# A change to a kernel

A Trainium2 kernel in Tile. Each change is traced through the code before it is run; then its result is given, and at the end why.

## The inputs

From the reference program:

~~~python
D_MODEL = 1024
BATCH = 1
SEQ = 128
DEPTH = 2
DEC_BATCH = 1
DEC_SEQ = 512
PAST_LEN = 128
GRID_W = 64
N_EVEN = (DEPTH + 1) // 2
N_ODD = DEPTH // 2
EPS = 1e-6
POOL_WIDTH = D_MODEL // 2
POOL_GROUPS = 4
POOL_GROUP_DIM = POOL_WIDTH // POOL_GROUPS
POOL_WINDOWS = (2, 4, 8, 16)
CONV_WIDTH = D_MODEL // 2
CONV_K = 3
EVEN_IN = POOL_WIDTH + 3 * CONV_WIDTH
EVEN_OUT = POOL_WIDTH + CONV_WIDTH
HEAD_DIM = 128
N_HEADS = D_MODEL // HEAD_DIM
N_KV_HEADS = N_HEADS // 4
QKV_WIDTH = (N_HEADS + 2 * N_KV_HEADS) * HEAD_DIM
Q_BLOCK = 128
ROPE_THETA = 10000.0
AXIS_DIM = HEAD_DIM // 2
D_FF = ((8 * D_MODEL // 3 + 255) // 256) * 256
kernel_name = "hybrid_pool_conv_gqa_diffusion_step"
_drawn_inputs = setup_inputs
def setup_inputs(seed: int = 0) -> dict:
    key = jax.random.key(seed)
    ks = jax.random.split(key, 24)
    nrm = lambda k, shape, s: jax.random.normal(k, shape, jnp.float32) * s
    return {
        "x_prompt": nrm(ks[0], (BATCH, SEQ, D_MODEL), 1.0),
        "x_sample": nrm(ks[1], (DEC_BATCH, DEC_SEQ, D_MODEL), 1.0),
        "cache_k": nrm(ks[2], (DEC_BATCH, N_ODD, PAST_LEN, N_KV_HEADS, HEAD_DIM), 1.0),
        "cache_v": nrm(ks[3], (DEC_BATCH, N_ODD, PAST_LEN, N_KV_HEADS, HEAD_DIM), 1.0),
        "c": nrm(ks[4], (DEC_BATCH, D_MODEL), 1.0),
        "c_ctx": nrm(ks[5], (D_MODEL,), 1.0),
        "w_ada": nrm(ks[6], (DEPTH, D_MODEL, 6 * D_MODEL), 0.5 * D_MODEL ** -0.5),
        "b_ada": nrm(ks[7], (DEPTH, 6 * D_MODEL), 0.02),
        "norm_g": 1.0 + nrm(ks[8], (DEPTH, 2, D_MODEL), 0.02),
        "w_in_even": nrm(ks[9], (N_EVEN, D_MODEL, EVEN_IN), D_MODEL ** -0.5),
        "pool_w": nrm(ks[10], (N_EVEN, POOL_GROUPS, POOL_GROUP_DIM, POOL_GROUP_DIM), POOL_GROUP_DIM ** -0.5),
        "pool_scale": 1.0 + nrm(ks[11], (N_EVEN, POOL_WIDTH), 0.02),
        "conv_w": nrm(ks[12], (N_EVEN, CONV_K, CONV_WIDTH), CONV_K ** -0.5),
        "conv_b": nrm(ks[13], (N_EVEN, CONV_WIDTH), 0.02),
        "w_out_even": nrm(ks[14], (N_EVEN, EVEN_OUT, D_MODEL), EVEN_OUT ** -0.5),
        "w_qkv": nrm(ks[15], (N_ODD, D_MODEL, QKV_WIDTH), D_MODEL ** -0.5),
        "q_gain": 1.0 + nrm(ks[16], (N_ODD, HEAD_DIM), 0.02),
        "k_gain": 1.0 + nrm(ks[17], (N_ODD, HEAD_DIM), 0.02),
        "w_o": nrm(ks[18], (N_ODD, N_HEADS * HEAD_DIM, D_MODEL), (N_HEADS * HEAD_DIM) ** -0.5),
        "w_ffn_in": nrm(ks[19], (DEPTH, D_MODEL, 2 * D_FF), D_MODEL ** -0.5),
        "w_ffn_out": nrm(ks[20], (DEPTH, D_FF, D_MODEL), D_FF ** -0.5),
        "final_g": 1.0 + nrm(ks[21], (D_MODEL,), 0.02),
    }
def setup_inputs(seed=0):
    import zlib
    import numpy as np
    out = dict(_drawn_inputs(seed))
    spreads = {}
    factors = {'cache_k': 8.0,
     'cache_v': 6.512,
     'pool_scale': 8.0,
     'conv_b': 8.0,
     'q_gain': 8.0,
     'k_gain': 8.189,
     'final_g': 7.473}
    for name, (base, spread) in spreads.items():
        noise = np.random.default_rng([zlib.crc32(name.encode()), seed]).standard_normal(out[name].shape)
        drawn = base * np.exp(spread * noise) if base else spread * noise
        out[name] = __import__('jax').numpy.asarray(drawn.astype(out[name].dtype))
    for name, factor in factors.items():
        out[name] = (out[name] * factor).astype(out[name].dtype)
    return out
~~~

## The kernel

This version passes the check below.

~~~python
from contextlib import ExitStack
import numpy as np
import concourse.bass as bass
import concourse.tile as tile
from concourse import mybir
from concourse._compat import with_exitstack
F32 = mybir.dt.float32
F32R = mybir.dt.float32r
AF = mybir.ActivationFunctionType
ALU = mybir.AluOpType
AX = mybir.AxisListType
P = 128
D = 1024
KB = D // P
CTX = 128
LAT = 512
T = CTX + LAT
HT = T // 2
TX = T + 2
DFF = 2816
FB = DFF // P
HEADS = 8
KVH = 2
EPS = 1e-6
SM = P**-0.5
WC = 256
GROUPS = ((0, 8), (8, 16), (16, 22))
WINDOWS = (2, 4, 8, 16)
PAD = 8
UL = PAD + CTX + PAD + LAT + PAD
S_C = 0
S_NG = 16
S_PS = 48
S_CW = 52
S_CB = 64
S_QG = 68
S_KG = 69
S_FG = 70
S_BA = 78
NS = S_BA + 96
C_ID = 0
C_SEL = 128
C_EDGE = 130
NC = C_EDGE + 4 * 32
@with_exitstack
def hybrid_step(
    ctx: ExitStack,
    tc: tile.TileContext,
    xT,
    crows,
    small,
    konst,
    rope,
    ckT,
    cv,
    wada0,
    wada,
    win,
    pw,
    wout,
    wqkv,
    wo,
    wfi,
    wfo,
    yT,
    nkT,
    nvT,
):
    nc = tc.nc
    V, S, G, PE = nc.vector, nc.scalar, nc.gpsimd, nc.tensor
    pers = ctx.enter_context(tc.tile_pool(name="pers", bufs=1))
    wpool = ctx.enter_context(tc.tile_pool(name="wpool", bufs=2))
    tpool = ctx.enter_context(tc.tile_pool(name="tpool", bufs=8))
    psum = ctx.enter_context(tc.tile_pool(name="psum", bufs=3, space=bass.MemoryType.PSUM))
    ps_turn = [0, 3]
    def ps_tile(name, at=None):
        if at is None:
            at = ps_turn[0] % ps_turn[1]
            ps_turn[0] += 1
        return psum.tile([P, 2, 512], F32, tag=f"mm{at}", bufs=1, name=name)
    def ps_small(name):
        return psum.tile([P, 512], F32, tag="one", bufs=2, name=name)
    def tmp(name):
        return tpool.tile([P, UL], F32, tag="t", name=name)
    x = pers.tile([P, KB, T], F32, name="x")
    bufA = (pers.tile([P, KB, TX], F32R, name="ah"), pers.tile([P, KB, TX], F32R, name="al"))
    bufB = (pers.tile([P, KB, TX], F32R, name="bh"), pers.tile([P, KB, TX], F32R, name="bl"))
    sm = pers.tile([P, NS], F32, name="sm")
    kc = pers.tile([P, NC], F32, name="kc")
    ones = pers.tile([P, P], F32, name="ones")
    onesr = pers.tile([P, P], F32R, name="onesr")
    epst = pers.tile([P, 1], F32, name="epst")
    mod = [pers.tile([P, 48, 2], F32, name=f"mod{l}") for l in range(2)]
    sc = {(l, n): pers.tile([P, KB, 2], F32, name=f"sc{l}{n}") for l in range(2) for n in range(2)}
    rstd = pers.tile([P, T], F32, name="rstd")
    silc = pers.tile([P, KB, 2], F32, name="silc")
    shr = pers.tile([P, KB, 4], F32R, name="shr")
    ident = kc[:, C_ID : C_ID + P]
    def edge(g):
        return kc[:, C_EDGE + 32 * g : C_EDGE + 32 * g + 32].rearrange("p (s e c) -> p s e c", s=2, e=2)
    SEG = ((0, 0, CTX), (1, CTX, T))
    THREE = ((0, 0), (0, 1), (1, 0))
    def halves(ap):
        return ap.rearrange("p (a b) -> p a b", a=2)
    def flat(ps):
        return ps.rearrange("p a b -> p (a b)")
    def pmain(ps):
        return ps[:, :, 0:HT]
    def bias(ev, cond):
        return ev[:, T + cond : T + cond + 1]
    def pair(dst, src, how=lambda a: a, eng=V):
        h, l = how(dst[0]), how(dst[1])
        S.activation(h, src, AF.Copy)
        eng.tensor_tensor(out=l, in0=src, in1=h.bitcast(F32), op=ALU.subtract)
    class Pipe:
        def __init__(self):
            self.due, self.now = [], 0
        def later(self, n, fn):
            self.due.append((self.now + n, fn))
        def run_due(self):
            ready = [f for d, f in self.due if d <= self.now]
            self.due = [(d, f) for d, f in self.due if d > self.now]
            for f in ready:
                f()
        def step(self, mm=None, post=None):
            self.now += 1
            if mm:
                mm()
            self.run_due()
            if post:
                post()
    pipe = Pipe()
    class Stream:
        eng = V
        def __init__(self, jobs):
            self.jobs, self.raw, self.parts = jobs, {}, {}
            self.loaded = self.done = self.at = 0
        def load(self, upto, cut=False):
            while self.loaded < min(upto, len(self.jobs)):
                src, name, _ = self.jobs[self.loaded]
                raw = wpool.tile([P] + list(src.shape[1:]), F32, tag="raw", name=f"raw_{name}")
                for h in range(2 if cut else 1):
                    part = slice(P * h, P * h + P) if cut else slice(None)
                    nc.sync.dma_start(raw[:, :, part], src[:, :, part])
                self.raw[self.loaded] = raw
                self.loaded += 1
        def split(self, upto, ahead=True):
            while self.done <= min(upto, 2 * len(self.jobs) - 1):
                i, half = divmod(self.done, 2)
                self.load(i + 1)
                name, view = self.jobs[i][1:]
                src = view(self.raw[i], half)
                self.parts[self.done] = tuple(
                    wpool.tile([P] + list(src.shape[1:]), F32R, tag=t, bufs=3, name=f"{t}_{name}_{half}") for t in ("wh", "wl")
                )
                pair(self.parts[self.done], src, eng=self.eng)
                if half and ahead:
                    self.load(i + 3)
                self.done += 1
        def next(self):
            p = self.at
            self.at += 1
            self.split(self.at)
            return self.parts.pop(p)
    def block_mm(ps, w, rhs, kn, ext=False, mcol=0, k0=0, ks=None):
        cols = slice(mcol * P, mcol * P + P)
        span = ((0, 0, HT), (1, HT, TX if ext else T))
        for k in ks or range(kn):
            for a, b in THREE:
                for h, lo, hi in span:
                    PE.matmul(
                        ps[:, h, 0 : hi - lo],
                        w[a][:, k, cols],
                        rhs[b][:, k0 + k, lo:hi],
                        start=k == 0 and a == b,
                        stop=k == kn - 1 and a == 1,
                    )
    def ada_pe(ch, acc, quarters):
        for q in quarters:
            raw = ada_raw.pop(0)
            for j in range(2):
                k = 2 * q + j
                PE.matmul(acc[0:2, :], silc[:, k, :], raw[:, j, :], start=k == 0, stop=k == KB - 1)
    def ada_row(ch, acc):
        row = tmp(f"row_{ch}")[0:2, 0:512]
        S.activation(row, acc[0:2, :], AF.Copy)
        return row
    def ada_turn(ch, row):
        ps = ps_small(f"adat_{ch}")
        for b in range(4):
            PE.matmul(
                ps[:, 2 * b : 2 * b + 2],
                row[:, b * P : b * P + P],
                kc[0:2, C_SEL : C_SEL + 2],
                start=True,
                stop=True,
            )
        ada_done(0, 4 * ch, ps[:, 0:8].rearrange("p (b c) -> p b c", c=2))
    class AdaDve:
        def __init__(self, jobs):
            self.todo = [(l, b0, n, b) for l, b0, n in jobs for b in range(n)]
            self.at, self.raw = 0, []
        def load(self):
            at = self.at + len(self.raw)
            if at < len(self.todo):
                raw = p1.tile([P, D], F32, tag="araw", bufs=6, name=f"rawa_{at}")
                nc.sync.dma_start(raw, wada[at])
                self.raw.append(raw)
        def run(self, rows, hold=True):
            for _ in range(rows):
                if self.at == len(self.todo):
                    return
                l, b0, n, b = self.todo[self.at]
                if not self.raw:
                    self.load()
                raw = self.raw.pop(0)
                self.at += 1
                if b == 0:
                    self.got = p1.tile([P, 8, 2, 2], F32, tag="got", bufs=2, name=f"got_{l}_{b0}")
                for c in range(2):
                    for q in range(2):
                        cols = slice(512 * q, 512 * q + 512)
                        op = V.tensor_tensor_reduce(
                            out=junk,
                            in0=raw[:, cols],
                            in1=silb[:, c, cols],
                            scale=1.0,
                            scalar=0.0,
                            op0=ALU.mult,
                            op1=ALU.add,
                            accum_out=self.got[:, b, c, q : q + 1],
                        )
                        if hold:
                            tc.keep_in_program_order(op)
                if b == n - 1:
                    two = self.got[:, 0:n]
                    V.tensor_tensor(out=two[:, :, :, 0], in0=two[:, :, :, 0], in1=two[:, :, :, 1], op=ALU.add)
                    ada_done(l, b0, two[:, :, :, 0])
                self.load()
    def ada_done(l, b0, got):
        n = got.shape[1]
        V.tensor_tensor(
            out=mod[l][:, b0 : b0 + n, :],
            in0=got,
            in1=sm[:, S_BA + 48 * l + b0 : S_BA + 48 * l + b0 + n, None].broadcast_to((P, n, 2)),
            op=ALU.add,
        )
        part, k0 = divmod(b0, 8)
        if part in (1, 4):
            g0 = S_NG + 8 * (2 * l + part // 3) + k0
            V.scalar_tensor_tensor(
                out=sc[l, part // 3][:, k0 : k0 + n, :],
                in0=mod[l][:, b0 : b0 + n, :],
                scalar=1.0,
                in1=sm[:, g0 : g0 + n, None].broadcast_to((P, n, 2)),
                op0=ALU.add,
                op1=ALU.mult,
            )
        known.add((l, part, k0 + n))
    known = set()
    class Norm:
        def __init__(self, name):
            self.name = name
            self.acc = tmp(f"ssq_{name}")
            self.n = 0
        def add(self, k, eng=None, cols=slice(0, T), pool_only=False):
            if pool_only and k > 1:
                sq = self.sq
            else:
                sq = self.sq = tmp(f"sq_{self.name}_{k}") if k else self.acc
            if pool_only:
                G.tensor_tensor(out=sq[:, cols], in0=x[:, k, cols], in1=x[:, k, cols], op=ALU.mult)
            else:
                S.activation(sq[:, cols], x[:, k, cols], AF.Square)
            if k:
                (eng or G).tensor_tensor(out=self.acc[:, cols], in0=self.acc[:, cols], in1=sq[:, cols], op=ALU.add)
        def finish(self, span=None, spare=7, eng=None):
            rsqrt_of(self.acc, rstd, self.name, 1, span, spare, eng)
    def log_exp_tables():
        tc.keep_in_program_order(S.preload_act_table_set("natural_log_exp_and_others"))
    def rsqrt_of(acc, out, name, f, span=None, spare=None, eng=None):
        if span is None:
            a, b, cut = 0, T, halves
            ps = ps_tile(f"ms_{name}")
            ms = pmain(ps)
            to = [(ps[:, h, 0:HT], h * HT, h * HT + HT) for h in range(2)]
        else:
            a, b = span
            cut = lambda t: t
            ms = ps_small(f"ms_{name}_{a}")[:, 0 : b - a]
            to = [(ms, a, b)]
        if spare is None:
            for p, lo, hi in to:
                PE.matmul(p, ones, acc[:, lo:hi], start=True, stop=True)
        else:
            pair(bufB, acc[:, a:b], lambda t: t[:, spare, a:b], eng or V)
            for i in range(2):
                for p, lo, hi in to:
                    PE.matmul(p, onesr, bufB[i][:, spare, lo:hi], start=i == 0, stop=i == 1)
        y, ac = tmp(f"y_{name}_{a}")[:, a:b], acc[:, a:b]
        S.activation(cut(y), ms, AF.Ln, bias=epst, scale=float(f))
        S.activation(y, y, AF.Exp, scale=-0.5)
        S.activation(ac, y, AF.Square)
        V.scalar_tensor_tensor(out=cut(ac), in0=ms, scalar=EPS / f, in1=cut(ac), op0=ALU.add, op1=ALU.mult)
        V.tensor_scalar(ac, ac, -0.5 * f, 1.5, op0=ALU.mult, op1=ALU.add)
        V.tensor_tensor(out=out[:, a:b], in0=y, in1=ac, op=ALU.mult)
    def prep(k, dst, l, n):
        assert (l, 3 * n + 1, 4 if (l, 3 * n + 1, 4) in known and k < 4 else 8) in known
        h, lo = dst
        s = sc[l, n]
        for c, a, b in SEG:
            S.activation(h[:, k, a:b], x[:, k, a:b], AF.Identity, scale=s[:, k, c : c + 1])
        for c, a, b in SEG:
            V.scalar_tensor_tensor(
                out=lo[:, k, a:b],
                in0=x[:, k, a:b],
                scalar=s[:, k, c : c + 1],
                in1=h[:, k, a:b].bitcast(F32),
                op0=ALU.mult,
                op1=ALU.subtract,
            )
    def prep_shift(dst, l, n):
        assert (l, 3 * n, 8) in known
        h, lo = dst
        sh = mod[l][:, 24 * n : 24 * n + 8, :]
        V.tensor_copy(h[:, :, T:TX], sh)
        V.tensor_tensor(out=lo[:, :, T:TX], in0=sh, in1=h[:, :, T:TX].bitcast(F32), op=ALU.subtract)
    def update(m, l, gate0, parts):
        assert (l, gate0 // 8, 8) in known
        for c, a, b, got in parts:
            xs = x[:, m, a:b]
            V.scalar_tensor_tensor(
                out=xs,
                in0=got[:, 0 : b - a],
                scalar=mod[l][:, gate0 + m, c : c + 1],
                in1=xs,
                op0=ALU.mult,
                op1=ALU.add,
            )
    def residual(ps, m, l, gate0):
        parts = ((0, 0, CTX, ps[:, 0]), (1, CTX, HT, ps[:, 0, CTX:]), (1, HT, T, ps[:, 1]))
        update(m, l, gate0, parts)
    def scaled_main(ps, name):
        ev = tmp(name)
        V.tensor_tensor(out=halves(ev[:, 0:T]), in0=pmain(ps), in1=halves(rstd), op=ALU.mult)
        return ev
    def scaled(ps, name):
        ev = scaled_main(ps, name)
        S.activation(ev[:, T:TX], ps[:, 1, HT : HT + 2], AF.Copy)
        return ev
    def shifted(ev):
        for c, a, b in SEG:
            S.activation(ev[:, a:b], ev[:, a:b], AF.Identity, bias=bias(ev, c))
        return ev
    def by_cols(raw, half):
        n = raw.shape[2] // 2
        return raw[:, :, half * n : half * n + n]
    def w_jobs():
        for t in range(8):
            yield win[t], f"in{t}", by_cols
        for t in range(4):
            yield wout[t], f"out{t}", by_cols
        for l in range(2):
            if l:
                for t in range(6):
                    yield wqkv[t], f"qkv{t}", by_cols
                for t in range(4):
                    yield wo[t], f"wo{t}", by_cols
            for gi, (f0, f1) in enumerate(GROUPS):
                for t in range(f0, f1):
                    yield wfi[l, t], f"fi{l}_{t}", by_cols
                for t in range(4):
                    yield wfo[l, t, :, f0:f1, :], f"fo{l}_{gi}_{t}", by_cols
    ws = Stream(list(w_jobs()))
    def project(name, rhs, kn, n, done, ext=False, each=None, start=0):
        for i in range(start, n):
            ps = ps_tile(f"{name}_{i}")
            w = ws.next()
            if each:
                each(i)
            pipe.step(lambda: block_mm(ps, w, rhs, kn, ext=ext), lambda: done(i, ps))
    def updater(l, gate0, nrm, then):
        def done(k, ps):
            residual(ps, k, l, gate0)
            prep(k, *then)
            nrm.add(k)
            if k == KB - 1:
                prep_shift(*then)
                log_exp_tables()
                pipe.later(1, lambda: [nrm.finish(span) for span in ((0, HT), (HT, T))])
        return done
    def ffn(l, xin, hid, each=None, last=None):
        def part_a(j, psa):
            ea = scaled(psa, f"ea{l}_{j}")
            for c, a, b in SEG:
                S.activation(ea[:, a:b], ea[:, a:b], AF.Silu, bias=bias(ea, c))
            return ea
        def part_b(j, ea, psb):
            eb = scaled(psb, f"eb{l}_{j}")
            for c, a, b in SEG:
                V.scalar_tensor_tensor(
                    out=ea[:, a:b], in0=eb[:, a:b], scalar=bias(eb, c), in1=ea[:, a:b], op0=ALU.add, op1=ALU.mult
                )
            pair(hid, ea[:, 0:T], lambda t: t[:, j, 0:T])
        for gi, (f0, f1) in enumerate(GROUPS):
            held = {}
            def in_done(i, ps):
                j, b = divmod(i, 2)
                if b:
                    part_b(j, held.pop(j), ps)
                else:
                    held[j] = part_a(j, ps)
            project(f"fi{l}_{gi}", xin, KB, 2 * (f1 - f0), in_done, ext=True, each=each)
            if gi < len(GROUPS) - 1:
                project(f"fo{l}_{gi}", hid, f1 - f0, KB, lambda k, ps: residual(ps, k, l, 40), each=each)
            else:
                last(f1 - f0)
    nc.sync.dma_start(sm, small)
    with tc.tile_pool(name="pool1", bufs=1) as p1:
        silb = p1.tile([P, 2, D], F32, tag="silb", name="silb")
        junk = p1.tile([P, 512], F32, tag="junk", name="junk")
        ada_raw = []
        def ada_load(ch):
            for q in range(4):
                raw = p1.tile([P, 2, 512], F32, tag="araw", bufs=6, name=f"raw_ada{ch}_{q}")
                nc.sync.dma_start(raw, wada0[(ch + 1) // 2 if ch < 3 else 2, q])
                ada_raw.append(raw)
        startup = ExitStack()
        startup.enter_context(tc.manual_schedule())
        ada = AdaDve(
            [(0, 4, 4)] + [(0, 8 * p, 8) for p in (2, 4, 3, 5)] + [(1, 8 * p, 8) for p in (1, 0, 2, 4, 3, 5)]
        )
        ada_load(2)
        nc.sync.dma_start(kc, konst)
        nc.sync.dma_start(x[:, 0:4, :], xT[:, 0:4, :])
        ada_load(3)
        ws.load(1, cut=True)
        nc.sync.dma_start(x[:, 4:8, :], xT[:, 4:8, :])
        nc.sync.dma_start(silb, crows[None].broadcast_to((P, 2, D)))
        ada.load()
        ada.load()
        ada_load(0)
        ws.load(2, cut=True)
        ada.load()
        ada.load()
        pwr = p1.tile([P, 512], F32, tag="pwr", name="pwr").rearrange("p (g c) -> p g c", g=4)
        nc.sync.dma_start(pwr, pw)
        ws.load(3)
        G.memset(ones, 1.0 / D)
        G.tensor_copy(onesr, ones)
        G.memset(epst, EPS)
        S.activation(silc, sm[:, S_C : S_C + 16].rearrange("p (k c) -> p k c", c=2), AF.Silu)
        nrm = Norm("a0")
        first = [ps_tile(f"pi_{m}") for m in range(3)]
        def first_mm(m, ks):
            block_mm(first[m], ws.parts[m], bufA, KB, ks=ks)
        acc = {ch: ps_small(f"adap_{ch}") for ch in (2, 3)}
        ada_pe(2, acc[2], range(4))
        row = ada_row(2, acc[2])
        ada_pe(3, acc[3], range(1))
        ada_turn(2, row)
        ada_pe(3, acc[3], range(1, 4))
        for k in range(4):
            nrm.add(k, pool_only=True)
        prep(0, bufA, 0, 0)
        prep(1, bufA, 0, 0)
        prep(2, bufA, 0, 0)
        ws.split(0, ahead=False)
        row = ada_row(3, acc[3])
        prep(3, bufA, 0, 0)
        ws.split(1, ahead=False)
        first_mm(0, range(0, 2))
        ada_turn(3, row)
        first_mm(0, range(2, 4))
        first_mm(1, range(4))
        for k in range(4, 8):
            prep(k, bufA, 0, 0)
        S.activation(silb, silb, AF.Silu)
        for k in range(4, 8):
            nrm.add(k)
        first_mm(0, range(4, 8))
        first_mm(1, range(4, 8))
        ada.run(2, hold=False)
        ws.split(2, ahead=False)
        ada.run(2, hold=False)
        S.preload_act_table_set("natural_log_exp_and_others")
        acc = ps_small("adap_0")
        ada_pe(0, acc, range(4))
        row = ada_row(0, acc)
        nrm.finish((0, HT), None)
        first_mm(2, range(0, 1))
        ada_turn(0, row)
        first_mm(2, range(1, 5))
        prep_shift(bufA, 0, 0)
        for b, t in enumerate(bufA):
            V.tensor_copy(shr[:, :, 2 * b : 2 * b + 2], t[:, :, T:TX].bitcast(F32))
        nrm.finish((HT, T), None)
        fev = [scaled_main(first[m], f"ev_{m}") for m in range(1)]
        def first_bias(m):
            pb = ps_small(f"fbias_{m}")
            for k in range(KB):
                for i in range(2):
                    PE.matmul(
                        pb[0:4, 0:P],
                        shr[:, k, :],
                        ws.parts[m][i][:, k, :],
                        start=k == 0 and i == 0,
                        stop=k == KB - 1 and i == 1,
                    )
            row = tmp(f"frow_{m}")[0:4, 0:P]
            S.activation(row, pb[0:4, 0:P], AF.Copy)
            return row
        def first_turn(m, row):
            pb = ps_small(f"fturn_{m}")
            PE.matmul(pb[:, 0:2], row, kc[0:4, C_SEL : C_SEL + 2], start=True, stop=True)
            S.activation(fev[m][:, T:TX], pb[:, 0:2], AF.Copy)
        first_mm(2, range(5, 6))
        row = first_bias(0)
        ws.split(3, ahead=False)
        fev.append(scaled_main(first[1], "ev_1"))
        first_mm(2, range(6, 8))
        fev.append(scaled_main(first[2], "ev_2"))
        pwp = tuple(t[:, KB - 1, 0:512].rearrange("p (g c) -> p g c", g=4) for t in bufB)
        pair(pwp, pwr)
        first_turn(0, row)
        rows = [first_bias(m) for m in (1, 2)]
        for m in (1, 2):
            first_turn(m, rows[m - 1])
        ws.split(4, ahead=False)
        startup.close()
        def seqs(pad):
            return ((0, pad, CTX), (1, 2 * pad + CTX, LAT))
        def ends(t, a, n, w):
            full = t[:, a : a + n]
            d = [list(v) for v in full.ap]
            return bass.AP(
                tensor=full.tensor,
                offset=full.offset,
                ap=[d[0], [d[-1][0] * (n - w), 2], [d[-1][0], w]],
            )
        def pool_branch(g, ev):
            up = tmp(f"up_{g}")
            for z in (0, PAD + CTX, 2 * PAD + T):
                G.memset(up[:, z : z + PAD], 0.0)
            for c, o, n in seqs(PAD):
                a = c * CTX
                S.activation(up[:, o : o + n], ev[:, a : a + n], AF.Identity, bias=bias(ev, c))
            w, cur, lo, hi = 1, up, 0, UL
            while w < WINDOWS[g]:
                nxt = tmp(f"s_{g}_{w}")
                q = w // 2
                lo, hi = (lo + 1, hi) if w == 1 else (lo + q, hi - q)
                back, on = (1, 0) if w == 1 else (q, q)
                G.tensor_tensor(
                    out=nxt[:, lo:hi], in0=cur[:, lo - back : hi - back], in1=cur[:, lo + on : hi + on], op=ALU.add
                )
                w, cur = 2 * w, nxt
            pipe.later(2, lambda: pool_mid(g, up, cur))
        def pool_mid(g, up, cur):
            pl = tmp(f"pl_{g}")
            for c, o, n in seqs(PAD):
                e = ends(cur, o, n, PAD)
                V.tensor_tensor(out=e, in0=e, in1=edge(g)[:, c], op=ALU.mult)
                V.scalar_tensor_tensor(
                    out=pl[:, c * CTX : c * CTX + n],
                    in0=cur[:, o : o + n],
                    scalar=1.0 / WINDOWS[g],
                    in1=up[:, o : o + n],
                    op0=ALU.mult,
                    op1=ALU.subtract,
                )
            plp = tuple(t[:, (5, 6, 4, 5)[g], 0:T] for t in bufB)
            pair(plp, pl[:, 0:T])
            pipe.later(3, lambda: pool_end(g, plp))
        def pool_end(g, plp):
            py = ps_tile(f"py_{g}")
            for a, b in THREE:
                for h in range(2):
                    PE.matmul(
                        py[:, h, 0:HT],
                        pwp[a][:, g, :],
                        plp[b][:, h * HT : h * HT + HT],
                        start=a == b,
                        stop=a == 1,
                    )
            s = sm[:, S_PS + g : S_PS + g + 1]
            S.activation(halves(bufB[0][:, g, 0:T]), pmain(py), AF.Identity, scale=s)
            V.scalar_tensor_tensor(
                out=halves(bufB[1][:, g, 0:T]),
                in0=pmain(py),
                scalar=s,
                in1=halves(bufB[0][:, g, 0:T].bitcast(F32)),
                op0=ALU.mult,
                op1=ALU.subtract,
            )
        ZL = T + 3
        def conv_sum(j, evc, evv):
            z = tmp(f"z_{j}")
            for o in (0, CTX + 1, ZL - 1):
                G.memset(z[:, o : o + 1], 0.0)
            if j < 3:
                shifted(evc)
            for c, o, n in seqs(1):
                a = c * CTX
                if j < 3:
                    G.tensor_tensor(
                        out=z[:, o : o + n], in0=evc[:, a : a + n], in1=evv[:, a : a + n], op=ALU.mult
                    )
                else:
                    V.scalar_tensor_tensor(
                        out=z[:, o : o + n],
                        in0=evc[:, a : a + n],
                        scalar=bias(evc, c),
                        in1=evv[:, a : a + n],
                        op0=ALU.add,
                        op1=ALU.mult,
                    )
            cvt = tmp(f"cv_{j}")
            def cw(i):
                return sm[:, S_CW + 4 * i + j : S_CW + 4 * i + j + 1]
            inner = slice(1, ZL - 1)
            S.activation(cvt[:, inner], z[:, inner], AF.Identity, scale=cw(1), bias=sm[:, S_CB + j : S_CB + j + 1])
            for i, d, t in ((0, -1, evc), (2, 1, evv)):
                zd = z[:, 1 + d : ZL - 1 + d]
                if j < 3:
                    S.activation(t[:, inner], zd, AF.Copy, scale=cw(i))
                    G.tensor_tensor(out=cvt[:, inner], in0=cvt[:, inner], in1=t[:, inner], op=ALU.add)
                else:
                    V.scalar_tensor_tensor(
                        out=cvt[:, inner], in0=zd, scalar=cw(i), in1=cvt[:, inner], op0=ALU.mult, op1=ALU.add
                    )
            return cvt
        def conv_gate(j, evb, cvt):
            y = evb
            for c, o, n in seqs(1):
                a = c * CTX
                V.scalar_tensor_tensor(
                    out=y[:, a : a + n],
                    in0=evb[:, a : a + n],
                    scalar=bias(evb, c),
                    in1=cvt[:, o : o + n],
                    op0=ALU.add,
                    op1=ALU.mult,
                )
            pair(bufB, y[:, 0:T], lambda t: t[:, 4 + j, 0:T])
        evs = {}
        def mixer_in(i, ev):
            if i < 4:
                return pool_branch(i, ev)
            j, what = divmod(i - 4, 3)
            if what == 0:
                evs["c"] = ev
            elif what == 1:
                evs["z"] = conv_sum(j, evs["c"], shifted(ev))
            else:
                cvt = evs["z"]
                if j < 3:
                    pipe.later(1, lambda: conv_gate(j, ev, cvt))
                else:
                    conv_gate(j, ev, cvt)
        for m in range(3):
            ws.next()
            pipe.step(None, lambda: mixer_in(m, fev[m]))
        project(
            "pi",
            bufA,
            KB,
            13,
            lambda i, ps: mixer_in(i + 3, scaled(ps, f"ev_{i + 3}")),
            ext=True,
            each=lambda i: ada.run(1 + (i < 7) - (i >= 11)),
        )
        out_done = updater(0, 16, Norm("a1"), (bufA, 0, 1))
        fps = [ps_tile(f"po_{m}") for m in range(2)]
        fw = []
        for m in range(2):
            fw.append(ws.next())
            ada.run(1)
            pipe.step(lambda: block_mm(fps[m], fw[m], bufB, KB, ks=range(KB - 1)))
        for m in range(2):
            pipe.step(lambda: block_mm(fps[m], fw[m], bufB, KB, ks=(KB - 1,)), lambda: out_done(m, fps[m]))
        project("po", bufB, KB, KB, out_done, each=lambda i: ada.run(1), start=2)
        def last0(kn):
            project("fo0_2", bufB, kn, KB, updater(0, 40, Norm("b0"), (bufA, 1, 0)), each=lambda i: ada.run(1))
        ffn(0, bufA, bufB, each=lambda i: ada.run(1), last=last0)
        assert ada.at == len(ada.todo)
    with tc.tile_pool(name="pool2", bufs=1) as p2:
        def pair_tile(shape, name):
            return tuple(p2.tile(shape, F32R, tag=name + t, name=name + t) for t in "hl")
        ropes = p2.tile([P, 2, LAT], F32, tag="rope", name="ropes")
        nc.sync.dma_start(ropes, rope)
        cosT, sinT = ropes[:, 0, :], ropes[:, 1, :]
        kt = pair_tile([P, KVH, P + LAT], "kt")
        kx = pair_tile([P, KVH, CTX], "kx")
        vt = pair_tile([P, KVH, 6 * P], "vt")
        rq = p2.tile([P, HEADS, 2, 5], F32, tag="rq", name="rq")
        for dst, srcd, nm in ((kt, ckT, "ck"), (vt, cv, "cv")):
            raw = tmp(f"raw_{nm}")
            rv = raw[:, 0 : KVH * P].rearrange("p (h c) -> p h c", h=KVH)
            nc.sync.dma_start(rv, srcd)
            pair(dst, rv, lambda a: a[:, :, 0:P])
        def swap(ev, name):
            rs = tmp(f"rs_{name}")
            q = P // 4
            for i, j in ((0, 1), (1, 0), (2, 3), (3, 2)):
                nc.sync.dma_start(rs[q * i : q * i + q, 0:LAT], ev[q * j : q * j + q, CTX:T])
            return rs
        def turned(ev, rs):
            V.tensor_tensor(out=rs[:, 0:LAT], in0=rs[:, 0:LAT], in1=sinT, op=ALU.mult)
            G.tensor_tensor(out=ev[:, CTX:T], in0=ev[:, CTX:T], in1=cosT, op=ALU.mult)
            V.tensor_tensor(out=ev[:, CTX:T], in0=ev[:, CTX:T], in1=rs[:, 0:LAT], op=ALU.add)
        held_k = []
        def k_head(i, ps):
            ev = shifted(scaled(ps, f"k_{i}"))
            sq = tmp(f"ksq_{i}")
            S.activation(sq[:, 0:T], ev[:, 0:T], AF.Square)
            held_k.append(lambda: k_mid(i, ev, sq))
        def k_mid(i, ev, sq):
            for span in ((0, HT), (HT, T)):
                rsqrt_of(sq, sq, f"k{i}", KB, span, 6 + i)
            V.scalar_tensor_tensor(
                out=ev[:, 0:T],
                in0=ev[:, 0:T],
                scalar=sm[:, S_KG : S_KG + 1],
                in1=sq[:, 0:T],
                op0=ALU.mult,
                op1=ALU.mult,
            )
            rs = swap(ev, f"k{i}")
            pipe.later(1, lambda: k_end(i, ev, rs))
        def k_end(i, ev, rs):
            turned(ev, rs)
            nc.sync.dma_start(nkT[:, i, :], ev[:, 0:CTX])
            pair(kx, ev[:, 0:CTX], lambda a: a[:, i, :])
            pair(kt, ev[:, CTX:T], lambda a: a[:, i, P : P + LAT])
        def v_end(j, ev):
            pt = ps_tile(f"vt_{j}")
            for b in range(5):
                PE.transpose(flat(pt)[:, b * P : b * P + P], ev[:, b * P : b * P + P], ident)
            pair(vt, flat(pt)[:, P : 5 * P], lambda a: a[:, j, P : 5 * P])
            pair(vt, flat(pt)[:, 0:P], lambda a: a[:, j, 5 * P : 6 * P])
        def q_head(h, ps):
            ev = scaled(ps, f"q_{h}")
            sq = tmp(f"qsq_{h}")
            gain = sm[:, S_QG : S_QG + 1]
            S.activation(ev[:, TX : TX + 2], ps[:, 1, HT : HT + 2], AF.Identity, scale=gain)
            def rest():
                for c, a, b in SEG:
                    S.activation(sq[:, a:b], ev[:, a:b], AF.Square, bias=bias(ev, c))
                for c, a, b in SEG:
                    S.activation(ev[:, a:b], ev[:, a:b], AF.Identity, scale=gain, bias=bias(ev, c + 2))
                rs = swap(ev, f"q{h}")
                pipe.later(1, lambda: q_mid(h, sq))
                pipe.later(2 if h > 2 else 1, lambda: q_end(h, ev, rs))
            if h > 2:
                pipe.later(0, rest)
            else:
                rest()
        def q_end(h, ev, rs):
            turned(ev, rs)
            pair(bufB, ev[:, 0:T], lambda t: t[:, h, 0:T])
        def q_mid(h, sq):
            pm = ps_small(f"qms_{h}")
            for b in range(5):
                PE.matmul(pm[:, b : b + 1], sq[:, b * P : b * P + P], ones[:, 0:1], start=True, stop=True)
            y, t = sq[:, 0:5], sq[:, 8:13]
            S.activation(y, pm[:, 0:5], AF.Ln, bias=epst, scale=float(KB))
            S.activation(y, y, AF.Exp, scale=-0.5)
            V.tensor_tensor(out=t, in0=y, in1=y, op=ALU.mult)
            V.scalar_tensor_tensor(out=t, in0=pm[:, 0:5], scalar=EPS / KB, in1=t, op0=ALU.add, op1=ALU.mult)
            V.tensor_scalar(t, t, -0.5 * KB, 1.5, op0=ALU.mult, op1=ALU.add)
            for i, f in enumerate((SM, -SM)):
                V.scalar_tensor_tensor(out=rq[:, h, i, :], in0=y, scalar=f, in1=t, op0=ALU.mult, op1=ALU.mult)
        def qkv_done(i, ps):
            if i < 2:
                k_head(i, ps)
            elif i < 4:
                ev = shifted(scaled(ps, f"v_{i - 2}"))
                nc.sync.dma_start(nvT[:, i - 2, :], ev[:, 0:CTX])
                pipe.later(1, lambda: v_end(i - 2, ev))
                held_k.pop(0)()
            else:
                q_head(i - 4, ps)
        project("pq", bufA, KB, 7, qkv_done, ext=True)
        def column(n, name):
            return p2.tile([P, 4], F32, tag="st", bufs=8, name=name)[:, 0:n]
        def pt_tile(name):
            return tuple(p2.tile([P, 5, 2 * P], F32R, tag=f"pt{t}", name=name + t) for t in "hl")
        def normalise(u, pe, su):
            if u % 2:
                V.tensor_scalar(pe, pe, su, None, op0=ALU.mult)
            else:
                S.activation(pe, pe, AF.Copy, scale=su)
        class CtxUnit:
            def __init__(self, kv):
                self.kv, self.nm, self.hs = kv, f"c{kv}", slice(4 * kv, 4 * kv + 4)
            def scores(self):
                self.ps = ps_small(f"sc_{self.nm}").rearrange("p (h s) -> p h s", h=4)
                for hh in range(4):
                    for n, (a, b) in enumerate(THREE):
                        PE.matmul(
                            self.ps[:, hh, :],
                            bufB[a][:, 4 * self.kv + hh, 0:CTX],
                            kx[b][:, self.kv, :],
                            start=n == 0,
                            stop=n == 2,
                        )
            def peak(self):
                mx = self.mx = column(4, f"mx_{self.nm}")
                V.tensor_reduce(out=mx, in_=self.ps, axis=AX.X, op=ALU.max)
                V.tensor_tensor(out=mx, in0=mx, in1=rq[:, self.hs, 1, 0], op=ALU.mult)
            def exps(self):
                self.pe = tmp(f"pe_{self.nm}")[:, 0:512].rearrange("p (h s) -> p h s", h=4)
                mx, self.su = self.mx, column(4, f"su_{self.nm}")
                for b in range(4):
                    S.activation(
                        self.pe[:, b, :],
                        self.ps[:, b, :],
                        AF.Exp,
                        bias=mx[:, b : b + 1],
                        scale=rq[:, 4 * self.kv + b, 0, 0:1],
                        accum_out=self.su[:, b : b + 1],
                    )
            def weights(self):
                V.reciprocal(self.su, self.su)
                V.tensor_tensor(
                    out=self.pe, in0=self.pe, in1=self.su[:, :, None].broadcast_to((P, 4, P)), op=ALU.mult
                )
            def turn(self):
                pt = ps_small(f"t_{self.nm}")
                for hh in range(4):
                    PE.transpose(pt[:, hh * P : hh * P + P], self.pe[:, hh, :], ident)
                self.turned = pt
            def keep(self):
                self.pt = pt_tile(f"pt_{self.nm}")
                pair(self.pt, self.turned, lambda a: flat(a)[:, 0:512])
            def values(self):
                po = ps_small(f"o_{self.nm}")
                for n, (a, b) in enumerate(THREE):
                    PE.matmul(
                        po, vt[a][:, self.kv, 5 * P : 6 * P], flat(self.pt[b])[:, 0:512], start=n == 0, stop=n == 2
                    )
                self.po = po
            def store(self):
                pair(bufB, self.po.rearrange("p (h s) -> p h s", h=4), lambda a: a[:, self.hs, 0:CTX])
        class LatUnit:
            pts = {}
            def __init__(self, h, qb):
                self.h, self.qb, self.kv, self.nm = h, qb, h // 4, f"{h}_{qb}"
                self.key = h, qb // 2
                if not qb % 2:
                    self.values = None
            def scores(self):
                self.ps = ps_tile(f"s_{self.nm}", 0)
                q0 = CTX + self.qb * P
                for n, (a, b) in enumerate(THREE):
                    for hf in range(2):
                        PE.matmul(
                            self.ps[:, hf, 0:HT],
                            bufB[a][:, self.h, q0 : q0 + P],
                            kt[b][:, self.kv, hf * HT : hf * HT + HT],
                            start=n == 0,
                            stop=n == 2,
                        )
            def peak(self):
                mx = self.mx = column(1, f"mx_{self.nm}")
                V.tensor_reduce(out=mx, in_=pmain(self.ps), axis=AX.XY, op=ALU.max)
                V.tensor_scalar(mx, mx, rq[:, self.h, 1, self.qb + 1 : self.qb + 2], None, op0=ALU.mult)
            def exps(self):
                self.pe = tmp(f"pe_{self.nm}")[:, 0:T]
                mx, self.su = self.mx, column(1, f"su_{self.nm}")
                at = slice(self.qb + 1, self.qb + 2)
                S.activation(
                    halves(self.pe),
                    pmain(self.ps),
                    AF.Exp,
                    bias=mx,
                    scale=rq[:, self.h, 0, at],
                    accum_out=self.su,
                )
            def weights(self):
                V.reciprocal(self.su, self.su)
                normalise(self.qb, self.pe, self.su)
            def turn(self):
                pt = self.turned = ps_tile(f"t_{self.nm}", 1)
                for s in range(5):
                    PE.transpose(flat(pt)[:, s * P : s * P + P], self.pe[:, s * P : s * P + P], ident)
            def keep(self):
                i = self.qb % 2
                if not i:
                    self.pts[self.key] = pt_tile(f"pt_{self.nm}")
                pair(
                    self.pts[self.key],
                    flat(self.turned)[:, 0:T].rearrange("p (s q) -> p s q", s=5),
                    lambda a: a[:, :, i * P : i * P + P],
                )
            def values(self):
                got = self.pts.pop(self.key)
                po = ps_small(f"o_{self.nm}")
                for s in range(5):
                    for n, (a, b) in enumerate(THREE):
                        PE.matmul(
                            po[:, 0 : 2 * P],
                            vt[a][:, self.kv, s * P : s * P + P],
                            got[b][:, s, :],
                            start=s == 0 and n == 0,
                            stop=s == 4 and n == 2,
                        )
                self.po = po
            def store(self):
                c0 = CTX + (self.qb - 1) * P
                pair(bufB, self.po[:, 0 : 2 * P], lambda t: t[:, self.h, c0 : c0 + 2 * P])
        units = []
        for kv in range(KVH):
            for h in range(4 * kv, 4 * kv + 4):
                if h % 4 == 3:
                    units.append(CtxUnit(kv))
                units += [LatUnit(h, qb) for qb in range(4)]
        def pieces(name, rhs, kn, todo, cuts, ext, done, share=1, k0=0):
            box = {}
            def piece(i, c):
                if c == 0:
                    if i % share == 0:
                        box["w"] = ws.next()
                    box["ps"] = ps_tile(f"{name}_{i}", 2)
                n = kn // cuts
                block_mm(box["ps"], box["w"], rhs, kn, ext, i % share, k0, range(c * n, c * n + n))
                if c == cuts - 1:
                    ps = box["ps"]
                    return lambda: done(i, ps)
            return [lambda i=i, c=c: piece(i, c) for i in todo for c in range(cuts)]
        fills = pieces("pq", bufA, KB, range(7, 12), KB, True, qkv_done)
        fills += pieces("wa", bufB, 4, range(KB), 4, False, lambda m, ps: residual(ps, m, 1, 16), share=2)
        W_UNIT, W_VALUES, W_PIECE = 10, 12, 6
        work = len(units) * W_UNIT + len(units) // 2 * W_VALUES + len(fills) * W_PIECE
        spent, posts, ws.eng = 0, [], G
        with ExitStack():
            for u, unit in enumerate(units):
                pipe.now += 1
                for f in posts:
                    f()
                posts = []
                unit.scores()
                last = units[u - 2] if u > 1 and units[u - 2].values else None
                if last:
                    last.values()
                if u:
                    units[u - 1].turn()
                unit.peak()
                unit.exps()
                if u:
                    units[u - 1].keep()
                unit.weights()
                spent += W_UNIT + (W_VALUES if last else 0)
                while fills and not posts and spent + W_PIECE / 2 <= work * (u + 1) / len(units):
                    posts = [f for f in (fills.pop(0)(),) if f]
                    spent += W_PIECE
                if last:
                    last.store()
                pipe.run_due()
        ws.eng = V
        while fills:
            posts.append(fills.pop(0)())
        for f in posts:
            if f:
                f()
        def turn(unit):
            unit.turn()
            unit.keep()
        def finish(unit):
            unit.values()
            unit.store()
        pipe.later(1, lambda: turn(units[-1]))
        pipe.later(2, lambda: finish(units[-1]))
        wpart = [ws.next()]
        fw = [ps_tile(f"wb_{m}") for m in range(2)]
        for m in range(2):
            pipe.step(lambda: block_mm(fw[m], wpart[0], bufB, 4, mcol=m, k0=4, ks=range(3)))
        assert not pipe.due
        out_done = updater(1, 16, Norm("b1"), (bufA, 1, 1))
        for m in range(2):
            pipe.step(lambda: block_mm(fw[m], wpart[0], bufB, 4, mcol=m, k0=4, ks=(3,)), lambda: out_done(m, fw[m]))
        for m in range(2, KB):
            if not m % 2:
                wpart[0] = ws.next()
            ps = ps_tile(f"wb_{m}")
            pipe.step(
                lambda: block_mm(ps, wpart[0], bufB, 4, mcol=m % 2, k0=4), lambda: out_done(m, ps)
            )
    def last1(kn):
        nrm = Norm("fin")
        def gain(k, cols=slice(0, T)):
            S.activation(x[:, k, cols], x[:, k, cols], AF.Copy, scale=sm[:, S_FG + k : S_FG + k + 1])
        def whole(k, ps):
            residual(ps, k, 1, 40)
            nrm.add(k)
            gain(k)
        def out(cols, step):
            for k in range(KB):
                xs = x[:, k, cols]
                (G if k % 3 == 1 else V).tensor_tensor(out=xs, in0=xs, in1=rstd[:, cols], op=ALU.mult)
                if k % step == step - 1:
                    ks = slice(k + 1 - step, k + 1)
                    nc.sync.dma_start(yT[:, ks, cols], x[:, ks, cols])
        project("fo1_2", bufB, kn, KB - 2, whole)
        log_exp_tables()
        w = [ws.next(), ws.next()]
        ps = [ps_tile(f"fo1_2_{m}") for m in (KB - 2, KB - 1)]
        spans = ((0, 3 * P), (3 * P, T))
        for h, (lo, hi) in enumerate(spans):
            cols = slice(lo, hi)
            for m in range(2):
                for k in range(kn):
                    for a, b in THREE:
                        PE.matmul(
                            ps[m][:, h, 0 : hi - lo],
                            w[m][a][:, k, :],
                            bufB[b][:, k, cols],
                            start=k == 0 and a == b,
                            stop=k == kn - 1 and a == 1,
                        )
                parts = [(c, max(a, lo), min(b, hi)) for c, a, b in SEG if a < hi and b > lo]
                update(KB - 2 + m, 1, 40, [(c, a, b, ps[m][:, h, a - lo :]) for c, a, b in parts])
                nrm.add(KB - 2 + m, V, cols)
            nrm.finish((lo, hi), None)
            for m in range(2):
                gain(KB - 2 + m, cols)
        for h, (lo, hi) in enumerate(spans):
            out(slice(lo, hi), 2)
    ffn(1, bufA, bufB, last=last1)
def _constants():
    k = np.zeros((P, NC), np.float32)
    k[:, C_ID : C_ID + P] = np.eye(P)
    k[0:4, C_SEL : C_SEL + 2] = [[1, 0], [0, 1], [1, 0], [0, 1]]
    for g, w in enumerate(WINDOWS):
        for s, n in enumerate((CTX, LAT)):
            at = np.r_[0:PAD, n - PAD : n]
            cnt = np.clip(at + w // 2, 0, n) - np.clip(at - w // 2, 0, n)
            c0 = C_EDGE + 32 * g + 16 * s
            k[:, c0 : c0 + 16] = (np.float32(w) / cnt.astype(np.float32))[None]
    return k
def _rope():
    inv = (10000.0 ** (-np.arange(0, P // 2, 2) / (P // 2))).astype(np.float32)
    t = np.arange(LAT)
    row, col = (t // 64).astype(np.float32), (t % 64).astype(np.float32)
    ang = np.concatenate([inv[:, None] * row] * 2 + [inv[:, None] * col] * 2, 0).astype(np.float64)
    sign = np.repeat([-1.0, 1.0, -1.0, 1.0], P // 4)[:, None]
    return np.ascontiguousarray(np.stack([np.cos(ang), sign * np.sin(ang)], 1).astype(np.float32))
def _rows(v):
    return np.asarray(v).reshape(-1, P).T
def _tiles(w, cols=WC):
    k, n = w.shape[0] // P, w.shape[1] // cols
    return np.ascontiguousarray(w.reshape(k, P, n, cols).transpose(2, 1, 0, 3))
def _blocks(w, order):
    return w.reshape(len(w), -1, P)[:, list(order)].reshape(len(w), -1)
_IN_ORDER = [0, 1, 2, 3] + [b + j for j in range(4) for b in (8, 12, 4)]
_FFN_ORDER = [b + j for j in range(FB) for b in (0, FB)]
_ADA_ORDER = [4, 5, 6, 7]
_ADA_ORDER += [8 * p + b for p in (2, 4, 3, 5, 7, 6, 8, 10, 9, 11) for b in range(8)]
_SHAPES = (
    ("yT", (P, KB, T)),
    ("nkT", (P, KVH, CTX)),
    ("nvT", (P, KVH, CTX)),
)
def kernel(**inputs):
    import concourse.bacc as bacc
    from concourse.bass_utils import run_bass_kernel_spmd
    i = {k: np.asarray(v) for k, v in inputs.items()}
    xx = np.concatenate([i["x_prompt"][0], i["x_sample"][0]], 0)
    cc = np.stack([i["c_ctx"].reshape(KB, P), i["c"][0].reshape(KB, P)], 1).reshape(-1)
    small = np.concatenate(
        [
            _rows(v)
            for v in (
                cc,
                i["norm_g"],
                i["pool_scale"],
                i["conv_w"],
                i["conv_b"],
                i["q_gain"],
                i["k_gain"],
                i["final_g"],
                i["b_ada"],
            )
        ],
        1,
    )
    assert small.shape == (P, NS)
    arrays = {
        "xT": xx.reshape(T, KB, P).transpose(2, 1, 0),
        "crows": np.stack([i["c_ctx"], i["c"][0]]),
        "small": small,
        "konst": _constants(),
        "rope": _rope(),
        "ckT": i["cache_k"][0, 0].transpose(2, 1, 0),
        "cv": i["cache_v"][0, 0],
        "wada0": i["w_ada"][0].reshape(4, 2, P, 12, 512)[:, :, :, [0, 2, 3]].transpose(3, 0, 2, 1, 4),
        "wada": i["w_ada"].transpose(0, 2, 1).reshape(96, P, D)[_ADA_ORDER],
        "win": _tiles(_blocks(i["w_in_even"][0], _IN_ORDER)),
        "pw": i["pool_w"][0].transpose(1, 0, 2),
        "wout": _tiles(i["w_out_even"][0]),
        "wqkv": _tiles(_blocks(i["w_qkv"][0], (8, 9, 10, 11, 0, 1, 2, 3, 4, 5, 6, 7))),
        "wo": np.concatenate([_tiles(i["w_o"][0][g * 512 : g * 512 + 512], 512) for g in range(2)]),
        "wfi": np.stack([_tiles(_blocks(w, _FFN_ORDER)) for w in i["w_ffn_in"]]),
        "wfo": np.stack([_tiles(w) for w in i["w_ffn_out"]]),
    }
    arrays = {k: np.ascontiguousarray(v) for k, v in arrays.items()}
    nc = bacc.Bacc("TRN2", target_bir_lowering=False, num_devices=1)
    args = [nc.dram_tensor(k, v.shape, mybir.dt.from_np(v.dtype), kind="ExternalInput").ap() for k, v in arrays.items()]
    args += [nc.dram_tensor(k, s, F32, kind="ExternalOutput").ap() for k, s in _SHAPES]
    with tile.TileContext(nc) as tc:
        hybrid_step(tc, *args)
    out = run_bass_kernel_spmd(nc, [arrays], core_ids=[0]).results[0]
    y = np.asarray(out["yT"]).transpose(2, 1, 0).reshape(T, D)
    nk, nv = (np.asarray(out[k]).transpose(2, 1, 0)[None, None] for k in ("nkT", "nvT"))
    return tuple(np.ascontiguousarray(v) for v in (y[None, :CTX], y[None, CTX:], nk, nv))
~~~

## The check

Each version is built for the chip and then run in the instruction-level simulator with its race detector on. The run must end, and the outputs must be finite and agree with the reference within bounds. A version can fail by a data race, a semaphore race, a deadlock, NaN or inf, wrong values, a read of memory that it has not written, or a refusal by the build. The simulator fills memory that was never written with NaN and refuses most reads of bytes that still belong to an earlier tile. Tile gives a tile its slot at its first write; tiles of one tag take their slots in the order in which the code first writes them, while other ready work may be reordered; a deadlock over slots is found when the kernel is built.

## Change 1, to the kernel above

~~~diff
--- before.py
+++ after.py
@@ -952,7 +952,7 @@
                     units[u - 1].keep()
                 unit.weights()
                 spent += W_UNIT + (W_VALUES if last else 0)
-                while fills and not posts and spent + W_PIECE / 2 <= work * (u + 1) / len(units):
+                while fills and spent + W_PIECE / 2 <= work * (u + 1) / len(units):
                     posts = [f for f in (fills.pop(0)(),) if f]
                     spent += W_PIECE
                 if last:
~~~

### Trace

1. The diff has one hunk, in the attention loop. `while fills and not posts and spent + W_PIECE / 2 <= ...` loses `not posts`. The body `posts = [f for f in (fills.pop(0)(),) if f]` is unchanged. It touches how many fill pieces one unit takes and what `posts` holds afterwards, hence PSUM tag `mm2` (`ps_tile(..., 2)`), the weight stream tags `wh`/`wl`, and whatever the posted closures write: `bufB`, `rq`, `x`. No shape or index changes.

2. What a post is: in `piece`, only `c == cuts - 1` returns `lambda: done(i, ps)`; the other cuts return None. For "pq", `done` is `qkv_done`, which for i=7 calls `q_head(3, ps)`. That writes head 3's slice of `bufB` (through `q_end`) and `rq[:, 3, ...]` (through `q_mid`). The closures run at the next unit: `for f in posts: f()`.

3. Question: can an iteration follow one that returned a closure? The body assigns rather than appends, so the next pop would replace `[closure]` by `[]` or by another closure. The numbers decide it.

4. Budget. Units: 32 LatUnits + 2 CtxUnits = 34. Fills: 5*8 + 8*4 = 72. `work` = 34*10 + 17*12 + 72*6 = 340 + 204 + 432 = 976, about 28.71 per unit.

5. First trips. u=0: spent 10, limit 28.7; tests 13, 19, 25 pass, taking pieces 0, 1, 2; spent 28. u=1: spent 38, limit 57.4; tests 41, 47, 53 pass, pieces 3, 4, 5; spent 56. None returns a closure, so both conditions act alike here.

6. u=2: `units[0]` has qb=0 and `values` None, so `last` is None; spent 66, limit 86.1. Test 69 takes piece 6, spent 72. Test 75 takes piece 7, which is i=7, c=7: `posts = [done(7)]`, spent 78. Previously `not posts` ended the loop here. Now test 81 <= 86.1 passes; piece 8 (i=8, c=0) returns None, and `posts = []`. Spent 84; test 87 stops. The only reference to `done(7, ps)` is gone, so `q_head(3, ...)` is never called.

7. A middle trip. u=3 (spent 106) takes piece 9; u=4 (122, limit 143.53) takes 10 to 13, the last at test 143; u=5 (168) takes 14. u=6: spent 184, limit 200.9; piece 15 (i=8, c=7) is taken at 187, then 193 and 199 pass and overwrite it. Head 4 is lost too. The final trip need not be counted; the trailing `while fills:` uses `append` and cannot recover closures already dropped.

8. Does losing the evacuation block the build? The `mm2` tile of i=7 then has only PE writers; the tile of i=8 takes the slot once they finish. No wait names the missing reader. `pipe.due` simply receives fewer entries, so `assert not pipe.due` is unaffected. Temporaries of tag `t` are fewer. No slot cycle shows up.

9. Who reads head 3 first? Heads 0 to 2 fill u=0..11; u=12 is `CtxUnit(0)`. Its `scores` reads `bufB[a][:, 0..3, 0:CTX]`. Column 3 was written earlier through `pair(hid, ...)` in the layer 0 FFN, whose last group has j 0..5. `bufB` is one persistent tile, so that read is of stale but written bytes; it would yield wrong numbers, not a refusal.

10. Then `peak`: `in1=rq[:, self.hs, 1, 0]` with hs = 0..4. The only writer of `rq` is `q_mid`, `out=rq[:, h, i, :]`. With i=4..6 done by `project`, h=0, 1, 2 exist; h=3 has no writer anywhere. Could an earlier tile supply it? `rq` is a fresh tile in pool2, opened after pool1 closed. If pool2 reuses pool1's space in order, `rq` lies about 4096 + 10240 + 2048 + 12288 = 28672 bytes in, inside what `silb`, `junk`, `araw` occupied. Those bytes are either another tile's or never written; the simulator refuses the former, and the latter is an unwritten read. The exact address is not printed, but both cases are the same class.

11. Weighing: the dropped closure is fixed at trace time and independent of schedule. The first bad access that the checker sees is the Vector read of `rq[:, 3, 1, 0]` in `CtxUnit(0).peak`, before stale `bufB` data or missing residual updates could reach any output. The forecast is a failure on a read of bytes not written by their tile; NaN downstream is the less likely label.

Verdict before the run: it reads memory that it has not written, or goes out of bounds (chance of passing: 2 in 100).

### Result

The version read memory that it had not written, or went out of bounds.

~~~text
RuntimeError: Attempt to read data for sbuf tensor rq_6490 (id: 494) accessed memory that's potentially conflicting with
  - rawa_80_5195 (line 206, id: 411)
~~~

## Trying a fix

Steps 6 and 10 found this fault: `rq_6490` (id 494) is read where no `q_mid` wrote it, over bytes of pool1's `rawa_80_5195` (id 411), an `araw` tile. A repair can accumulate closures in `posts`; the trailing loop already appends, so only the assignment needs mending.

~~~diff
--- before.py
+++ after.py
@@ -954,5 +954,5 @@
                 spent += W_UNIT + (W_VALUES if last else 0)
                 while fills and spent + W_PIECE / 2 <= work * (u + 1) / len(units):
-                    posts = [f for f in (fills.pop(0)(),) if f]
+                    posts += [f for f in (fills.pop(0)(),) if f]
                     spent += W_PIECE
                 if last:
~~~

Every closure now survives to the next unit, so `q_mid` writes all of `rq`. The new risk is tag `mm2`: piece 8 comes before `done(7)` in the code and must wait for that evacuation. The evacuation needs nothing from piece 8, so no slot cycle is expected. No unit takes five pieces, so at most one closure is pending. The first piece reading head 3's output is index 43, after unit 18, whose end stores it. Chance of passing: 84 in 100.

The patched version passed the check.

The run confirms that an accumulated `posts` loses no closure that the outputs need, and that `mm2` closes no slot cycle; the patched version was not run on a chip. The patch cures the fault and keeps the whole change. It gives up some freedom: where a further piece follows a closure in one unit, that piece's matmuls wait for an evacuation posted in the next unit. No other place needs mending.

## Why change 1 failed

The deciding rule is the check's, and the message shows it at work: most reads of bytes that still belong to an earlier tile are refused, this Vector read among them, even inside a tile that got its slot through the writes for heads 0 to 2. The lost closure itself is in the code. Before the change, `not posts` ended the loop as soon as a closure was held, so the assignment never overwrote one. By the code a chip is harmed too: head 3's queries and scales are never produced.

The trace in hindsight. The forecast of a failure on bytes not written by their tile was right. Step 6 decided it: the recount gives tests 69, 75 and 81 against 86.1. Step 7 also holds: u=6 starts at 184, and 187, 193 and 199 pass against 200.9, losing head 4.

Step 10 left open whether the bytes were another tile's or never written; the message settles it as another tile's. Its layout guess of 28672 bytes (4096 + 10240 + 2048 + 12288) recounts and agrees with an `araw` owner. Step 8's view that nothing blocks the build is borne out, since the simulator ran.

The further losses, head 4 and any later overwritten closures, are absent from the patched version, where `posts +=` keeps each closure until the next unit, or the loop after the last one, calls it.

To carry over. When a loop condition that looks like pacing is removed, check whether the body assigns a result that the condition kept from being overwritten. Then run the budget by hand to the first iteration that follows a non-empty result, and find who reads what the lost callback would have written.
